# A change to a kernel

A Trainium2 kernel in raw Bass. Each change is traced through the code before it is run; then its result is given, and at the end why.

## The inputs

From the reference program:

~~~python
D_MODEL = 1024
BATCH = 1
SEQ = 1024
DEPTH = 1
CTX_LEN = 256
GRID_W = 64
FOURIER_GROUPS = 4
FOURIER_GROUP_DIM = 128
FOURIER_WIDTH = FOURIER_GROUPS * FOURIER_GROUP_DIM
MLA_HEADS = 8
QK_NOPE_DIM = 64
QK_ROPE_DIM = 32
V_HEAD_DIM = 64
Q_LORA_RANK = 256
KV_LORA_RANK = 128
MIX_WIDTH = FOURIER_WIDTH + MLA_HEADS * V_HEAD_DIM
KV_COL = FOURIER_WIDTH + Q_LORA_RANK
IN_WIDTH = FOURIER_WIDTH + Q_LORA_RANK + KV_LORA_RANK + QK_ROPE_DIM
D_FF = -(-8 * D_MODEL // (3 * 256)) * 256
ROPE_BASE = 10000.0
NORM_EPS = 1e-6
Q_BLOCK = 128
CHUNK = 64
BAND_PREV = 8
BAND = (BAND_PREV + 1) * CHUNK
REL_CLIP = 256
N_REL = REL_CLIP + CHUNK
W_A = D_MODEL // 2
HEAD_A = 64
H_A = W_A // HEAD_A
W_B = D_MODEL // 2
HEAD_B = 64
H_B = W_B // HEAD_B
DECAY_LORA = 64
A_LORA = 64
GATE_LORA = 128
D_FF_2 = 4 * D_MODEL
ATT_COLS = 3 * W_A
RWKV_COLS = 3 * W_B + DECAY_LORA + A_LORA + GATE_LORA
GATE_COLS = 2 * D_MODEL
IN_COLS = ATT_COLS + RWKV_COLS + GATE_COLS
RMS_EPS = 1e-6
def setup_inputs(seed=0):
    out = dict(first_inputs(seed))
    for name, value in second_inputs(seed + 1).items():
        if name != "x":
            out[name + "_2"] = value
    return out
def setup_inputs(seed=0):
    import zlib
    import numpy as np
    out = dict(_drawn_inputs(seed))
    spreads = {}
    factors = {'ctx': 2.764, 'g_q_a': 6.383, 'a0_2': 2.76}
    for name, (base, spread) in spreads.items():
        noise = np.random.default_rng([zlib.crc32(name.encode()), seed]).standard_normal(out[name].shape)
        drawn = base * np.exp(spread * noise) if base else spread * noise
        out[name] = __import__('jax').numpy.asarray(drawn.astype(out[name].dtype))
    for name, factor in factors.items():
        out[name] = (out[name] * factor).astype(out[name].dtype)
    return out
~~~

## The kernel

This version passes the check below. Parts that the changes do not touch are left out, as marked.

~~~python
from contextlib import ExitStack
import numpy as np
import concourse.bass as bass
from concourse import mybir
F32 = mybir.dt.float32
F32R = mybir.dt.float32r
ALU = mybir.AluOpType
ACT = mybir.ActivationFunctionType
AX = mybir.AxisListType
KB = 1024
BASE = 16512
EPS = 1e-6
# ... lines 13 to 79 left out
class Engine:
    def __init__(self, kernel, op, name):
        self.k, self.op, self.name, self.seen, self.sent, self.own = kernel, op, name, {}, {}, None
    def event(self, name, *events, step=1):
        self.own = events[0]
        return self.k.number(name, events, step)
# ... lines 86 to 91 left out
    def wait_ge(self, *events):
        for event in events:
            if event is None:
                continue
            if isinstance(event, list):
                self.wait_ge(*event)
                continue
            name, n = self.k.events.get(event, (None, 0)) if self.k.counting else self.k.events[event]
            if n > self.seen.get(name, 0):
                self.seen[name] = n
                self.op.wait_ge(self.k.sem(name), n)
class Kernel:
# ... lines 104 to 118 left out
        for event in events:
# ... lines 120 to 133 left out
    def settle(self, group, b):
        before = self.tenant[b]
        self.tenant[b], self.bank_of[group] = group, b
        return b, None if before is None else ("read", before)
    def out(self, group, n=512, at=0, rows=slice(0, 128)):
        o = self.bank_of[group] * 512 + at
        return self.ps[rows, o:o + n]
# ... lines 141 to 149 left out
    def stat(self, i, n=1):
        return self.ST[:, i % 64:i % 64 + n]
# ... lines 152 to 158 left out
def copy(e, out, src):
    return e.op.activation(out, src, ACT.Copy) if e is e.k.act else e.op.tensor_copy(out, src)
class Turn:
    def __init__(self, k, name, XN, nt, ready, dst):
        self.k, self.name, self.XN, self.ready, self.dst = k, name, XN, ready, dst
# ... lines 164 to 170 left out
    def tile_tensor(self, e, g, c, lo=0, hi=8):
# ... lines 172 to 175 left out
        for j in range(self.step):
            t = g * self.step + j
            e.wait_ge(self.ready(t))
            x = e.op.transpose(k.out(group, 128, 128 * j), self.XN[:, t, c * 128:(c + 1) * 128], k.cst("ident"))
        x.then_inc(*e.event(self.name + "_mm", ("mm", group)))
    def plain(self, e, scale, shift, g):
        for c in range(8):
            if (c % 2 == 0) == (e is self.k.act):
# ... lines 184 to 186 left out
                if e is self.k.act:
# ... lines 188 to 191 left out
class Stats:
    def __init__(self, k, name, junk):
        self.k, self.name, self.junk = k, name, junk
    def scalar(self, e, what, X, tiles, st):
        n = len(self.junk)
        for m, t in enumerate(tiles):
            if m and n == 1:
                e.wait_ge(("square", self.name, what, 0))
            x = e.op.activation(self.junk[t % n], X[:, t, :], ACT.Square, accum_out=st[:, m:m + 1])
# ... lines 201 to 206 left out
    def vector(self, e, what, st):
        e.wait_ge(("root", self.name, what))
        e.op.reciprocal(st, st).then_inc(*e.event(self.name + "_dve", ("rstd", self.name, what)))
        e.wait_ge(("rstd", self.name, what))
class Stream:
# ... lines 212 to 222 left out
    def ask(self, src, k, c, first, after=None):
# ... lines 224 to 226 left out
    def ask_at(self, place, sem, holder, src, k, c, first, after=None):
# ... lines 228 to 231 left out
    def add_halves(self, src, k, c, after=None):
# ... lines 233 to 267 left out
    def sync(self, e, upto):
        done = e.sent.get(self.name, 0)
        while done < len(self.asks) and self.asks[done][4] < upto:
# ... lines 271 to 273 left out
            if before is not None:
                e.wait_ge(("raw_done", self.name, before))
            elif n == 2:
# ... lines 277 to 287 left out
    def add(self, e, what, pair):
# ... lines 289 to 294 left out
        elif what == "s2":
            e.wait_ge(("raw", self.name, r1), ready("s1"))
            x = e.op.tensor_tensor(s2, s1, self.half(r1, 0), ALU.subtract)
        elif what == "s3":
# ... lines 299 to 314 left out
    def vector(self, e, upto):
        for s in self.ahead(e, upto, len(self.slots)):
            for x in self.lead.get(s, []):
                self.slot_sum(e, x)
            if isinstance(self.slots[s][0], int):
                n, j, last = self.slots[s]
                self.split(e, s, *([("raw_done", self.name, n)] if last and s not in self.kept else []))
                continue
            what, pair, sums = self.slots[s]
            if sums is not None:
                self.add(e, "s1", sums)
            if what == "s1":
                self.add(e, "s2", pair)
            if what == "a12":
                self.add(e, "s3", pair)
            self.split(e, s, *([("raw_done", self.name, pair[0])] if what == "s4" else [("raw_done", self.name, pair[1])] if what == "a22" else []))
            if what == "a12":
                self.add(e, "s4", pair)
class Split:
# ... lines 334 to 338 left out
    def tokens(self, c, t):
        s = slice(t % 4 * 128, t % 4 * 128 + 128)
        return self.high[t // 4][:, c, s], self.low[t // 4][:, c, s]
class RowsEnd:
    def __init__(self, k, name, Y, X, gain, XN, junk, norm, st):
        self.k, self.name, self.Y, self.X, self.gain, self.XN, self.junk, self.norm, self.st = k, name, Y, X, gain, XN, junk, norm, st
# ... lines 345 to 354 left out
    def take(self, e, cb, t, group):
        e.wait_ge(("squared", self.name, t, cb))
        c = slice(512 * cb, 512 * cb + 512)
# ... lines 358 to 379 left out
    def add(self, e, tp, *ready):
        half, X, Y = tp // 2, self.X, self.Y
        e.wait_ge(("rstd", self.name, half), *ready)
        for t in (2 * tp, 2 * tp + 1):
            e.wait_ge(*[("read", g) for g in self.groups(t)])
            s = self.parts(half, 0)[:, t % 4:t % 4 + 1]
            e.op.scalar_tensor_tensor(X[:, t, :], Y[:, t, :], s, X[:, t, :], ALU.mult, ALU.add).then_inc(
                *e.event(self.name + "_dve", ("x_row", self.name, t), *([("x", self.name, tp)] if t % 2 else [])))
    def x_square(self, e, tp):
        st = self.x_stat(tp)
        for m in range(2):
            t = 2 * tp + m
            e.wait_ge(("x_row", self.name, t), *([("x_squared", self.name, t - 1)] if t % 4 else [("squared", self.name, t + 3, cb) for cb in range(2)]))
            e.op.activation(self.junk, self.X[:, t, :], ACT.Square, accum_out=st[:, m:m + 1]).then_inc(
# ... lines 394 to 396 left out
    def x_norm(self, e, tp):
# ... lines 398 to 401 left out
        for m in range(2):
            t = 2 * tp + m
            e.wait_ge(("x_row", self.name, t))
            e.op.tensor_scalar(self.XN[:, t, :], self.X[:, t, :], st[:, m:m + 1], None, ALU.mult).then_inc(
# ... lines 406 to 412 left out
    def vector(self, e, half, n, x_in):
        if n == 0:
            self.sum(e, half)
        elif n == 1:
            self.rstd(e, half)
            self.add(e, 2 * half, x_in(2 * half))
        elif n == 2:
            self.add(e, 2 * half + 1, x_in(2 * half + 1))
        elif n in (3, 4) and self.norm:
            self.x_norm(e, 2 * half + n - 3)
    def sync(self, e, tp, dst, name):
        v = dst.rearrange("(t p) n -> p t n", p=128)
        e.wait_ge(("x", self.name, tp))
        e.op.dma_start(v[:, 2 * tp:2 * tp + 2, :], self.X[:, 2 * tp:2 * tp + 2, :]).then_inc(*e.load(f"{name}{tp}", ("stored", self.name, tp)))
    def stored(self):
        return [("stored", self.name, tp) for tp in range(4)]
def fence(e, n):
# ... lines 430 to 432 left out
    if e is e.k.pe:
# ... lines 434 to 447 left out
class Rows:
# ... lines 449 to 463 left out
    def tensor(self, e, ready, middle):
        k, w = self.k, self.stream.name
        for i, (half, cb) in enumerate(self.steps):
            groups = self.groups(half, cb)
            free = [k.settle(group, 4 * (i % 2) + j)[1] for j, group in enumerate(groups)]
            for p in range(self.n):
# ... lines 470 to 473 left out
                for j, group in enumerate(groups):
# ... lines 475 to 480 left out
                    elif used:
                        x.then_inc(*e.event(self.name + "_mm", *used))
    def evict(self, e, i):
        for group in self.groups(*self.steps[i]):
            _, cb, t = group
            if e is self.k.act:
# ... lines 487 to 501 left out
    def vector(self, e, middle, x_in):
        for i in range(4):
            for p in range(self.n):
                self.stream.vector(e, self.slot[i, p] + self.stream.SLOTS)
                if (i, p) in self.marks:
                    self.end.vector(e, 0, self.marks[i, p], x_in)
                if (i, p) in self.middle_at:
                    middle(e, self.middle_at[i, p])
            self.evict(e, i)
        self.stream.vector(e, self.upto + 8)
        for n in range(self.end.PORTIONS):
            self.end.vector(e, 1, n, x_in)
    def sync(self, e, x_back=None):
        self.stream.sync(e, self.at + 8)
        for i in range(4):
            for p in range(self.n):
                self.stream.sync(e, self.slot[i, p] + self.stream.SLOTS + 4)
                if (i, p) == (1, 0) and x_back is not None:
# ... lines 520 to 523 left out
        for tp in (2, 3):
            self.end.sync(e, tp, *self.store)
class Down:
# ... lines 527 to 538 left out
        self.kept_left = k.sb("S", [128, 512 * made], 0)
# ... lines 540 to 564 left out
    def add_right(self, what, g, part, w, lead):
# ... lines 566 to 571 left out
        elif sums:
# ... lines 573 to 601 left out
    def tensor(self, e, middle):
        k, w = self.k, self.stream.name
        for i, what in enumerate(self.ORDER):
            groups = [self.group(what, j) for j in range(4)]
            free = [("p1_copied", self.name, j) if what == "p6" else k.settle(group, self.BANKS[what] + j)[1] for j, group in enumerate(groups)]
            for g, part in enumerate(self.parts):
# ... lines 608 to 611 left out
                for j, group in enumerate(groups):
# ... lines 613 to 619 left out
                    elif used:
# ... lines 621 to 623 left out
        before = None
# ... lines 625 to 638 left out
    def evict_vector(self, e, what):
        name = self.name
        for j in range(4):
# ... lines 642 to 649 left out
            elif what == "p7":
# ... lines 651 to 664 left out
        elif what == "p3":
            for j in range(4):
                self.by_gain(e, 1, 4 + j)
        elif what == "p2":
# ... lines 669 to 683 left out
    def vector(self, e, middle, x_in):
        for i, what in enumerate(self.ORDER):
            for g in range(len(self.parts)):
                self.stream.vector(e, self.slot[i, g] + self.stream.SLOTS)
                if (i, g) == (0, 1):
                    self.up.last_sums(e)
                if (i, g) in self.marks:
                    self.end.vector(e, 0, self.marks[i, g], x_in)
                if (i, g) in self.middle_at:
                    middle(e, self.middle_at[i, g])
            self.evict_vector(e, what)
        self.stream.vector(e, self.upto + 8)
        for n in range(self.end.PORTIONS):
            self.end.vector(e, 1, n, x_in)
# ... lines 698 to 709 left out
        for tp in (2, 3):
            self.end.sync(e, tp, *self.store)
class Operand:
    def __init__(self, k, name, XN, before, scale, shift, first, middle, far):
        self.k, self.name, self.XN, self.before, self.scale, self.shift = k, name, XN, before, scale, shift
# ... lines 715 to 725 left out
    def tensor(self, e, g, tiles=range(8), lo=0, hi=8):
        k = self.k
        for c in tiles:
# ... lines 729 to 731 left out
            for j in range(4):
                t = g * 4 + j
                e.wait_ge(("xn", self.before.name, t))
                x = e.op.transpose(k.out(group, 128, 128 * j), self.XN[:, t, c * 128:(c + 1) * 128], k.cst("ident"))
            x.then_inc(*e.event(self.name + "_mm", ("mm", group)))
    def take(self, e, g, c):
# ... lines 738 to 741 left out
        if e is self.k.act:
# ... lines 743 to 796 left out
        before = None
# ... lines 798 to 803 left out
    def term(self, e, x, c):
# ... lines 805 to 820 left out
        elif x == "t2":
# ... lines 822 to 826 left out
class Seven:
# ... lines 828 to 880 left out
    def out(self, b):
        return self.block[b][0][:, :]
# ... lines 883 to 895 left out
        before = self.block[b][1]
# ... lines 897 to 910 left out
    def tensor(self, e):
        k, w = self.k, self.stream.name
        for what, i, a in self.work:
# ... lines 914 to 917 left out
            elif what == "in":
# ... lines 919 to 952 left out
    def scalar(self, e):
        before = None
        for q, (what, i, a) in enumerate(self.work):
# ... lines 956 to 959 left out
            if what == "in":
                self.whole_scalar(e, i, a)
                if self.terms(what, i, a) is not None:
# ... lines 963 to 969 left out
            elif what == "p2":
# ... lines 971 to 979 left out
    def vector(self, e):
        for q, (what, i, a) in enumerate(self.work):
            if what == "turn":
                self.operand.second_vector(e)
                continue
            self.stream.vector(e, self.upto(q))
            for b in self.sums_at(what, i):
                self.sum_block(e, b)
            if what == "in":
                self.whole_vector(e, i, a)
                if self.terms(what, i, a) is not None:
                    self.operand.terms_vector(e, self.terms(what, i, a))
            elif what in ("p6", "p7", "p4"):
                if q == len(self.work) - 1:
                    self.before_last(e)
                e.wait_ge(("product", self.name, what, i))
                self.sums(e, what, i)
    def sums(self, e, what, i):
# ... lines 998 to 1006 left out
        elif what == "p7":
# ... lines 1008 to 1058 left out
class Hidden:
# ... lines 1060 to 1074 left out
    def sums_at(self, what, i):
        j = self.pair_done(i - 1) if i else None
        return [(x, j) for x in self.AT.get(what, ())] if j is not None and what != "in" else []
# ... lines 1078 to 1172 left out
class Attend:
# ... lines 1174 to 1190 left out
    def on_act(self, c):
        return self.bias is not None or c == 4
# ... lines 1193 to 1210 left out
    def tensor(self, e, scores, extra):
# ... lines 1212 to 1230 left out
        for i, turns, ahead in self.beats():
            parts = scores(ahead) if ahead is not None else []
# ... lines 1233 to 1247 left out
    def wait_value_place(self, e, i):
        if i == self.SECOND_BANK + 1:
            e.wait_ge(("read", self.k.tenant[self.PVB[1]]))
        elif i:
            e.wait_ge(("value_read", self.name, i - 1 if i <= self.SECOND_BANK else i - 2))
    def copy_turn(self, e, i, c):
# ... lines 1254 to 1258 left out
        x = e.op.activation(o, s, ACT.Copy) if e is self.k.act else e.op.tensor_copy(o, s)
        x.then_inc(*e.event(f"{self.name}_turn_{e.name}", ("turned", self.name, n)))
    def order(self, e, soft, values, extra):
        for i, turns, ahead in self.beats():
            parts = self.parts(ahead) if ahead is not None else 0
            for n in range(max(len(turns), parts)):
                if n < len(turns) and (e is self.k.act) == self.on_act(turns[n]):
# ... lines 1266 to 1272 left out
    def exponential(self, e, i):
        n = self.width(i)
        e.wait_ge(("max", self.name, i), ("turn", self.name, i - 2, "last") if i >= 2 else None)
        e.op.activation(self.P[i % 2][:, 0:n], self.Sb[i % 2][:, 0:n], ACT.Exp, bias=self.k.stat(2 * i), scale=1.0, accum_out=self.k.stat(2 * i + 1)).then_inc(
            *e.event(self.name + "_exp", ("exp", self.name, i)))
    def biased(self, e, i):
# ... lines 1279 to 1284 left out
        e.op.tensor_reduce(self.k.stat(2 * i), self.Sb[i % 2][:, 0:n], AX.X, ALU.max, negate=True).then_inc(
# ... lines 1286 to 1288 left out
    def vector(self, e, extra):
        def values(i):
            h, t = self.items[i]
            sm = self.k.stat(2 * i + 1)
            o = self.value_place(i)
            e.wait_ge(("exp", self.name, i))
            e.op.reciprocal(sm, sm).then_inc(*e.event(self.name + "_soft", ("over_sum", self.name, i)))
            e.wait_ge(("over_sum", self.name, i), ("value", self.name, i))
            e.op.tensor_scalar(self.O[:, t, h * 64:(h + 1) * 64], o, sm, None, ALU.mult).then_inc(*e.event(self.name + "_soft", ("value_read", self.name, i)))
        self.order(e, lambda i: self.biased(e, i), values, extra)
# ... lines 1299 to 1307 left out
class Mix:
    def __init__(self, k):
# ... lines 1310 to 1312 left out
        self.XN = k.sb("XN", [128, 8, 1024], 124)
        self.XC2 = k.sb("XC2", [128, 2, 1024], 183)
        self.AR = k.sb("AR", [128, 2048], 164)
# ... lines 1316 to 1324 left out
        self.rows = [k.sb("BG", [128, 2, 1024], o) for o in (183, 191)]
# ... lines 1326 to 1330 left out
        self.turn_x = Turn(k, "turn_x", self.XN, 8, lambda t: ("xn0", t), lambda c, g: self.plain[g][:, c, :])
        self.stats_c, self.stats_x = Stats(k, "norm_c", [self.XC2[:, t, :] for t in range(2)]), Stats(k, "norm_x", [self.XN[:, t, :] for t in range(8)])
# ... lines 1333 to 1340 left out
    def w_split(self, e, i, m):
        columns = slice(128 * m, 128 * m + (64 if (i, m) == (8, 1) else 128))
        src, (hi, lo) = self.weight(i)[:, :, columns], self.w_part(i, columns)
        e.wait_ge(("ring", i))
        if e is self.k.act:
            e.wait_ge({8: None, 9: ("mm", ("turn_x", 1, 7))}.get(i, ("mm", ("kr", "ctx"))))
            e.op.activation(hi, src, ACT.Copy).then_inc(*e.event("ada_act", ("w_in_high", i, m)))
        else:
            e.wait_ge(("w_in_high", i, m))
            e.op.tensor_tensor(lo, src, hi.bitcast(F32), ALU.subtract).then_inc(*e.event("ada_dve", ("w_in_low", i, m)))
    def x_take(self, e, g, c):
        group = ("turn_x", g, c)
        o, src = self.plain[g][:, c, :], self.k.out(group)
        e.wait_ge(("mm", group))
        if e is self.k.act:
            x = e.op.activation(o, src, ACT.Identity, scale=self.scale_x(c), bias=self.shift_x(c))
        else:
            x = e.op.tensor_scalar(o, src, self.scale_x(c), self.shift_x(c), ALU.mult, ALU.add)
        x.then_inc(*e.event(f"turn_x_{e.name}", ("read", group)))
    def x_split(self, e, g, p):
        s = slice(2 * p, 2 * p + 2)
        src, (hi, lo) = self.plain[g][:, s, :], [t[:, s, :] for t in self.x[g]]
        e.wait_ge(("read", ("turn_x", g, 2 * p)), ("read", ("turn_x", g, 2 * p + 1)))
        if e is self.k.act:
            e.op.activation(hi, src, ACT.Copy).then_inc(*e.event("ada_act", ("x_high", g, p)))
        else:
            e.wait_ge(("x_high", g, p))
            e.op.tensor_tensor(lo, src, hi.bitcast(F32), ALU.subtract).then_inc(*e.event("ada_dve", ("x_low", g, p)))
    def ctx_split(self, e):
        hi, lo = [t[:, :, :] for t in self.ctx]
        e.wait_ge(*[("read", ("turn_c", 0, c)) for c in range(8)])
        if e is self.k.act:
            e.wait_ge(("mm", ("turn_x", 1, 7)))
            e.op.activation(hi, self.ctx_plain[:, :, :], ACT.Copy).then_inc(*e.event("ada_act", "ctx_high"))
        else:
            e.wait_ge("ctx_high")
            e.op.tensor_tensor(lo, self.ctx_plain[:, :, :], hi.bitcast(F32), ALU.subtract).then_inc(*e.event("ada_dve", "ctx_low"))
    def parts(self, e):
        first = 0 if e is self.k.act else 1
        for g in range(2):
            self.x_take(e, g, first)
            for p in range(4):
                if p < 3:
# ... lines 1384 to 1390 stand in the diff
        if e is k.act:
            e.wait_ge("ctx")
            self.stats_c.scalar(e, 0, self.XC, (0, 1), k.stat(0, 2))
            return
        self.stats_c.vector(e, 0, k.stat(0, 2))
        e.wait_ge("ctx")
        for t in range(2):
            e.op.tensor_scalar(self.XC2[:, t, :], self.XC[:, t, :], k.stat(t), None, ALU.mult).then_inc(*e.event("ada_dve", ("xcn", t)))
    def ctx_parts(self, e):
        self.turn_c.plain(e, self.scale_c, self.shift_c, 0)
        self.ctx_split(e)
        self.w_split(e, 8, 1)
    def sync_weight(self, e, i):
        if i >= 5:
            e.wait_ge(("ring_used", i - 5))
        o = self.ring[i % 5][:, :] if i < 8 else self.weight(i)
        e.op.dma_start(o, self.asks[i]).then_inc(*e.load(f"ring{i % 5}", ("ring", i)))
    def sync(self, e):
        k = self.k
        e.op.dma_start(k.CO[:, :], k.d["cols"]).then_inc(*e.load("cols", "cols"))
        for i in range(8):
            self.sync_weight(e, i)
            if i == 4:
# ... lines 1414 to 1421 stand in the diff
        for n, (i, h, src) in enumerate(self.late):
            if n == 0:
                e.wait_ge(("ring_used", 7))
            if n == 1:
                e.wait_ge(("mm", ("turn_c", 0, 7)))
            if n >= 3:
                e.wait_ge(("late_used", n - 3))
            e.op.dma_start(self.late_ring[n % 3][:, :], src).then_inc(*e.load(f"mod{n % 3}", ("late", n)))
        e.wait_ge(("late_used", 15))
        for j in range(2):
            for q in range(2):
                e.op.dma_start(self.rows[j][:, q, :], d["rows"][2 * j + q:2 * j + q + 1, :].broadcast_to([128, 1024])).then_inc(
                    *e.load(f"gain{j}{q}", ("late_row", j, q)))
    def tensor(self, e):
        k = self.k
        for q in range(4):
            k.bank(("ada", q))
        row = lambda q: k.out(("ada", q), rows=slice(0, 2))
        e.wait_ge("silu")
        for i in range(8):
            e.wait_ge(("ring", i))
            for q in range(4):
                x = mm(e, row(q), k.SC[:, 2 * i:2 * i + 2], self.ring[i % 5][:, 512 * q:512 * q + 512], i == 0, i == 7)
                if i == 7 and q < 3:
                    x.then_inc(*e.event("ada_mm", ("mm", ("ada", q))))
            x.then_inc(*e.event("ada_mm", ("ring_used", i), *([("mm", ("ada", 3))] if i == 7 else [])))
        k.bank("ada_columns")
        e.wait_ge("consts")
        for m in range(16):
            e.wait_ge(("read", ("ada", m // 4)))
            x = mm(e, k.out("ada_columns", 2, 2 * m), self.AR[0:2, m * 128:(m + 1) * 128], k.cst("ident")[0:2, 0:2], True, True)
        x.then_inc(*e.event("ada_mm", ("mm", "ada_columns")))
        self.turn_x.tensor(e, 0)
    def scalar(self, e):
        k = self.k
        e.wait_ge("cols")
        e.op.activation(k.SC[:, :], k.vec("c", 0, 16), ACT.Silu).then_inc(*e.event("ada_act", "silu"))
# ... lines 1459 to 1482 stand in the diff
        e.op.tensor_tensor(k.MC[:, 0:32], k.out("ada_columns", 32), k.vec("b_mix", 0, 32), ALU.add).then_inc(
            *e.event("ada_dve", "mix_shift", ("read", "ada_columns")))
        e.wait_ge("mix_shift")
        e.op.scalar_tensor_tensor(k.G1[:, 0:16], k.MC[:, 16:32], 1.0, k.vec("g_mix", 0, 16), ALU.add, ALU.mult).then_inc(*e.event("ada_dve", "mix_gain"))
    def late_vector(self, e, upto):
        k = self.k
        for n, (i, h, _) in enumerate(self.late[:upto]):
            if n < e.sent.get("late", 0):
                continue
            e.wait_ge(("late", n))
            for j in range(2):
                o, w = self.late_sum[2 * h + j][:, :], self.late_ring[n % 3][:, j * 1024:(j + 1) * 1024]
                s = k.SC[:, 2 * i:2 * i + 1]
                if i == 0:
                    x = e.op.tensor_scalar(o, w, s, None, ALU.mult)
                else:
                    e.wait_ge(("late_sum", 2 * h + j, i - 1))
                    x = e.op.scalar_tensor_tensor(o, w, s, o, ALU.mult, ALU.add)
                x.then_inc(*e.event("ada_dve", ("late_sum", 2 * h + j, i), *([("late_used", n)] if j else [])))
        e.sent["late"] = max(upto, e.sent.get("late", 0))
    def late_tensor(self, e):
        k = self.k
        for j, q in ((0, 0), (1, 3)):
            for a, b in HALVES:
                bank, free = k.bank(("late_row", j, a))
                e.wait_ge(free, ("late_sum", q, 7))
                mm(e, k.out(("late_row", j, a)), k.cst("ones"), self.late_sum[q][:, a:b], True, True).then_inc(*e.event("ada_mm", ("mm", ("late_row", j, a))))
        bank, free = k.bank("late_col")
        e.wait_ge(free, ("late_sum", 1, 7), ("late_sum", 2, 7))
        for m in range(16):
            x = mm(e, k.out("late_col", 1, m), self.late_sum[1 + m // 8][:, m % 8 * 128:(m % 8 + 1) * 128], k.cst("ones")[:, 0:1], True, True)
        x.then_inc(*e.event("ada_mm", ("mm", "late_col")))
    def late_end(self, e):
        k = self.k
        for j, dst in enumerate((k.GP, k.GF)):
            e.wait_ge(("late_row", j, 0), ("late_row", j, 1), ("mm", ("late_row", j, 0)), ("mm", ("late_row", j, 512)))
            for a, b in HALVES:
                e.op.tensor_tensor(dst[:, a:b], k.out(("late_row", j, a)), self.rows[j][:, 0, a:b], ALU.add).then_inc(
                    *e.event("ada_dve", ("read", ("late_row", j, a))))
            e.wait_ge(("read", ("late_row", j, 0)), ("read", ("late_row", j, 512)))
            e.op.tensor_tensor(dst[:, :], dst[:, :], self.rows[j][:, 1, :], ALU.mult).then_inc(*e.event("ada_dve", ("row_gain", j)))
        e.wait_ge(("mm", "late_col"))
        e.op.tensor_tensor(k.MC[:, 32:48], k.out("late_col", 16), k.vec("b_ffn", 0, 16), ALU.add).then_inc(*e.event("ada_dve", "ffn_shift", ("read", "late_col")))
        e.wait_ge("ffn_shift")
        e.op.scalar_tensor_tensor(k.G1[:, 16:24], k.MC[:, 40:48], 1.0, k.vec("g_ffn", 0, 8), ALU.add, ALU.mult).then_inc(*e.event("ada_dve", "ffn_gain"))
class Project:
# ... lines 1529 to 1549 left out
    def sync(self, e):
        k, d, mix = self.k, self.k.d, self.mix
        for i in range(9, 12):
            mix.sync_weight(e, i)
# ... lines 1554 to 1578 left out
    def product(self, e, n, c):
        k, mix = self.k, self.mix
        group, i, m0, of, a, b = self.groups[n]
        w, src = mix.w_part(i, slice(m0, m0 + 128)), mix.x[a // 512] if of == "x" else mix.ctx
# ... lines 1583 to 1594 left out
    def copied(self, e, n, which):
# ... lines 1596 to 1599 left out
        copy(e, self.place(group, a, b), self.k.out(group, b - a)).then_inc(*e.event(f"proj_{e.name}", ("read", group)))
    def scalar(self, e):
        self.copied(e, 0, 0)
        for m in range(2):
            self.mix.w_split(e, 9, m)
        self.mix.ctx_parts(e)
        for n in range(2, len(self.groups)):
            self.copied(e, n, 0)
            if n in self.SPLIT:
                for m in range(2):
                    self.mix.w_split(e, self.SPLIT[n], m)
# ... lines 1611 to 1616 left out
    def vector(self, e):
        for m in range(2):
            self.mix.w_split(e, 9, m)
        self.copied(e, 1, 1)
        self.mix.ctx_parts(e)
        for n in range(2, len(self.groups)):
            self.copied(e, n, 1)
            if n in self.SPLIT:
                for m in range(2):
                    self.mix.w_split(e, self.SPLIT[n], m)
            if n in self.LATE:
                self.mix.late_vector(e, self.LATE[n])
            if n in self.SUM:
                self.latent.vector(e, self.SUM[n])
            if n == 14:
                self.mix.late_end(e)
            if n == 15:
                self.fourier.maps_copy(e, 1)
            if n == 6:
                self.rotary_ctx(e)
            if n in (12, 13):
                self.rotary(e, {12: 0, 13: 512}[n])
            if n == 16:
                self.attention.rows_vector(e)
# ... lines 1641 to 1650 left out
    def rotary_ctx(self, e):
        group = ("kr", "ctx")
        e.wait_ge(("mm", group), ("mm", ("turn_x", 1, 7)))
        e.op.tensor_copy(self.KC[64:96, :], self.k.out(group, 256, 0, slice(64, 96))).then_inc(*e.event("proj_dve", ("read", group)))
def rope(e, p, group, dst, a, b, name, sum_event, *read_events, psum=None):
    src = (lambda lo, hi: p.k.out(group, b - a, 0, slice(lo, hi))) if psum is None else psum
# ... lines 1657 to 1690 left out
    def vector(self, e, n):
        k = self.k
        what, T, D, a, b, ready, ids = self.parts[n]
        o = k.out(("latent", n), b - a)
        e.wait_ge(("lat_rstd", n), *ready)
        for j, t in enumerate(T):
            s = t[:, a:b]
            x = e.op.scalar_tensor_tensor(s, s, k.vec("g_q", j) if what == "q" else k.vec("g_kv", 0), o, ALU.mult, ALU.mult)
        x.then_inc(*e.event("latent_dve", ("read", ("latent", n))))
class Fourier:
# ... lines 1701 to 1715 left out
    def maps_copy(self, e, i):
        e.wait_ge(("mm", ("wcs", i)), ("lat_sum", 6))
        copy(e, self.WCS[:, :, i, :], self.k.out(("wcs", i)).rearrange("p (g n) -> p g n", g=4)).then_inc(
# ... lines 1719 to 1763 left out
    def vector(self, e):
        k = self.k
        for what, g in self.order:
            pq = self.PQ[g % 2]
            for t in range(4) if what == "pq" else ():
                group = ("pq", g, t)
                e.wait_ge(("tm", g, t), ("mm", ("dft", g - 2, 1, 1)) if g >= 2 else None)
                e.op.tensor_tensor(pq[:, 0, t, :], k.out(group, 256), self.TM[t % 2][:, :], ALU.add)
                e.op.tensor_tensor(pq[:, 1, t, :], k.out(group, 256), self.TM[t % 2][:, :], ALU.subtract).then_inc(*e.event("four_dve", ("read", group)))
                yield
            for par in range(2) if what == "dft" else ():
                n, ac = 257 - par, self.AC[par]
                group = ("dft", g, par, 1)
                if par == 0:
                    dst1, dst2, s = self.catF[:, g, 0:513:2], self.catF[:, g, 1022:512:-2], 1
                else:
                    dst1, dst2, s = self.catF[:, g, 1:512:2], self.catF[:, g, 1023:512:-2], 0
                e.wait_ge(("read", ("dft", g, par, 0)), ("mm", group))
                e.op.tensor_tensor(dst1, ac[:, 0:n], k.out(group, n), ALU.add)
                e.op.tensor_tensor(dst2, ac[:, s:256], k.out(group, 256 - s, s), ALU.subtract).then_inc(*e.event("four_dve", ("read", group)))
                yield
                yield
class FirstAttention:
# ... lines 1787 to 1828 left out
    def side(self, job, a=0, b=512, rows=slice(0, 128)):
        o = self.side_bank(job) * 512
        return self.k.ps[rows, o + a:o + b]
    def bank(self, b, n=512, rows=slice(0, 128)):
        return self.k.ps[rows, b * 512:b * 512 + n]
    def values_at(self, h):
        return (slice(0, 64), slice(64, 128)) if h % 2 == 0 else (slice(64, 128), slice(0, 64))
# ... lines 1836 to 1838 left out
    def sync(self, e):
# ... lines 1840 to 1846 left out
        for tp in range(4):
            e.op.dma_start(self.k.X[:, 2 * tp:2 * tp + 2, :], xv[:, 2 * tp:2 * tp + 2, :]).then_inc(*e.load(f"x{tp}", ("x_here", tp)))
# ... lines 1849 to 1918 left out
    def side_tensor(self, e, job):
# ... lines 1920 to 1924 left out
        if what == "k":
            a, b = self.KEYS[i]
            e.wait_ge("w_k")
            x = mm(e, self.side(job, 0, b - a, slice(0, 64)), self.wk[:, h * 64:(h + 1) * 64], self.p.kv[:, a:b], True, True)
        elif what == "q":
# ... lines 1930 to 1932 left out
        elif what == "v":
# ... lines 1934 to 1936 left out
        else:
            e.wait_ge(("shift", h, i))
            for t in range(4):
                x = mm(e, self.side(job, t * 128, t * 128 + 128, slice(96, 97)), self.NX[:, h % 2, 4 * i + t:4 * i + t + 1], self.k.cst("ident"), True, True)
# ... lines 1941 to 1974 left out
    def side_scalar(self, e, job):
        what, h, i = job
        e.wait_ge(("side", *job))
        if what == "k":
            a, b = self.KEYS[i]
            e.op.activation(self.K[h % 2][0][0:64, a:b], self.side(job, 0, b - a, slice(0, 64)), ACT.Copy).then_inc(*e.event("att_act", ("k_high", h, i)))
        elif what == "q":
            e.wait_ge(("q_low", h - 1, i) if h else None)
            e.op.activation(self.queries(h, i)[0][0:64, :], self.side(job, rows=slice(0, 64)), ACT.Copy).then_inc(*e.event("att_act", ("q_psum", h, i)))
        elif what == "v":
            e.op.activation(self.v_place(self.V[h % 2][0], h, i), self.v_side(h, i, 0), ACT.Copy).then_inc(*e.event("att_act", ("v_high", h, i)))
            e.op.activation(self.v_place(self.V1[h % 2], h, i), self.v_side(h, i, 1), ACT.Copy).then_inc(*e.event("att_act", ("v_whole", h, i)))
        else:
            s = slice(i * 512, (i + 1) * 512)
            e.op.activation(self.Q[h % 2][0][96:97, s], self.side(job, rows=slice(96, 97)), ACT.Copy).then_inc(*e.event("att_act", ("row_high", h, i)))
# ... lines 1990 to 1994 left out
        rows, sums = self.values_at(h)
# ... lines 1996 to 2025 left out
    def vector(self, e):
        self.ones(e, 1)
        self.query_zero(e, 1)
        for n in range(self.FIRST, self.STEPS + 1):
            self.step_vector(e, n)
# ... lines 2031 to 2053 left out
    def max_vector(self, e, chunk):
# ... lines 2055 to 2057 left out
        e.op.tensor_reduce(self.NM[:, h % 2, t, i:i + 1], self.bank(self.MAX + self.chunks.index(chunk) % 2, b - a), AX.X, ALU.max, negate=True).then_inc(
            *e.event("att_dve", ("max", h, t, i)))
        if i == 2 and t % 4 == 3:
            s = slice(t - 3, t + 1)
            e.wait_ge(("max", h, t, 2))
            e.op.tensor_reduce(self.NX[:, h % 2, s], self.NM[:, h % 2, s, :], AX.X, ALU.min).then_inc(*e.event("att_dve", ("shift", h, t // 4)))
    def side_vector(self, e, what, h, i):
        if what == "k":
# ... lines 2066 to 2068 left out
            e.op.tensor_tensor(lo, self.side((what, h, i), 0, b - a, slice(0, 64)), hi.bitcast(F32), ALU.subtract).then_inc(*e.event("att_dve", ("k_low", h, i)))
        elif what == "q":
            s = slice(i * 512, (i + 1) * 512)
# ... lines 2072 to 2074 left out
            e.op.tensor_tensor(R, self.side((what, h, i), rows=slice(96, 128)), turn[96:128, s], ALU.mult).then_inc(*e.event("att_dve", ("q_sin", h, i)))
            e.op.tensor_tensor(Q, self.side((what, h, i), rows=slice(64, 96)), turn[64:96, s], ALU.mult).then_inc(*e.event("att_dve", ("q_cos", h, i)))
            e.wait_ge(("q_cos", h, i))
            e.op.tensor_tensor(Q, Q, R, ALU.add).then_inc(*e.event("att_dve", ("q_turned", h, i)))
        elif what == "v":
# ... lines 2080 to 2099 left out
class FirstOut:
    def __init__(self, k, four, att, stream):
        self.k, self.four, self.att, self.cat = k, four, att, att.cat
        att.after = self
        self.Y = k.sb("Y", [128, 8, 1024], 171)
        junk = k.sb("SQJ", [128, 1024], 203)[:, :]
        self.end = RowsEnd(k, "out1_end", self.Y, k.X, k.GP[:, :], self.Y, junk, True, 0)
        self.rows = Rows(k, "out1", self.cat, k.d["w_out"], self.Y, self.end, (k.d["spill"], "store"), stream)
# ... lines 2108 to 2113 left out
    def beside(self, e, n):
        scalar = e is self.k.act
# ... lines 2116 to 2119 left out
        elif m in (12, 14, 16, 18):
# ... lines 2121 to 2134 left out
    def vector(self, e, middle):
        e.wait_ge(("value", self.att.STEPS - 1), ("low_o", 14))
        for c in range(4):
            self.four_low(e, 1, c)
        self.att.over_sum(e, 15, 0, 512)
        self.att.quotient(e, 15, self.att.T_last)
        self.rows.stream.vector(e, self.rows.at + 6)
        self.att.unit_low(e, 15, self.att.T_last)
        self.rows.vector(e, middle, lambda tp: ("x_here", tp))
    def sync(self, e):
        self.rows.sync(e)
class Feed:
    def __init__(self, k, name, before, XN, ups, down, kind, scale, shift, hidden, X2, store, stream, norm):
        self.k = k
        operand = Operand(k, name + "_h", XN, before, scale, shift, 32, 64, 0)
# ... lines 2150 to 2152 left out
        self.before = before
# ... lines 2154 to 2160 left out
    def vector(self, e, middle):
        self.up.vector(e)
        self.down.vector(e, middle, lambda tp: ("x_back", self.up.name, tp))
# ... lines 2164 to 2166 left out
    def x_back(self, e, tp):
        v = self.k.d["spill"].rearrange("(t p) n -> p t n", p=128)
        e.wait_ge(("product", self.up.name, "p4", self.up.pairs - 1), *self.before.stored())
        e.op.dma_start(self.end.X[:, 2 * tp:2 * tp + 2, :], v[:, 2 * tp:2 * tp + 2, :]).then_inc(*e.load(f"x{tp}", ("x_back", self.up.name, tp)))
class SecondIn(Plain):
    TILES = (*range(8, 14), *range(8), *range(14, 42))
    SPLIT = 4
    def __init__(self, k, before, XN, stream):
        operand = Operand(k, "in2_h", XN, before, lambda c: k.vec("g2_mix", c), None, 0, 32, 64)
# ... lines 2176 to 2223 left out
    def from_bank(self, e, b, group):
# ... lines 2225 to 2230 left out
        else:
            x = copy(e, o, src)
# ... lines 2233 to 2280 left out
    def load_head(self, e, h, parts=range(6)):
        q, keys = h // 2, 4 + h // 2
        e.wait_ge(*self.kept(q), *self.kept(keys))
        for n in parts:
            m = (q, 42 + q, keys, keys, 42 + keys, 42 + keys)[n]
            rows, src = slice(64 * (n % 2), 64 * (n % 2) + 64), slice(64 * (h % 2), 64 * (h % 2) + 64)
# ... lines 2287 to 2299 left out
    def values_copy(self, e, m):
        g = 0 if e is self.k.act else 1
        group = ("turn_v", m, g)
        e.wait_ge(("mm", group))
        copy(e, self.V[:, 4 * g:4 * g + 4, m * 128:(m + 1) * 128], self.k.out(group).rearrange("p (u n) -> p u n", u=4)).then_inc(
# ... lines 2305 to 2309 left out
class Mixer:
# ... lines 2311 to 2314 left out
        into.after = self
# ... lines 2316 to 2421 left out
    def columns_of(self, j):
        return slice(512 * (j % 2), 512 * (j % 2) + 512)
# ... lines 2424 to 2580 left out
    def chunk_tensor(self, e, j, s):
        k, th = self.k, j % 2
        A16, N16, R1, R2m, Ak, Arb, Ark, A2, N2, Xm, RHS, Yv, Rv, Z = self.mats[s]
        rows = slice(64 * s, 64 * s + 64)
        name = lambda what: ("chunk", j, s, what)
        fm = lambda t, u: t[rows, (4 * th + u) * 128:(4 * th + u + 1) * 128]
        def tm(t, u, part=slice(0, 128)):
# ... lines 2588 to 2665 left out
        for h in range(2):
            part = slice(64 * h, 64 * h + 64)
# ... lines 2668 to 2682 left out
    def chunk_scalar(self, e, j, s):
        k, th = self.k, j % 2
        A16, N16, R1, R2m, Ak, Arb, Ark, A2, N2, Xm, RHS, Yv, Rv, Z = self.mats[s]
        rows, c0 = slice(64 * s, 64 * s + 64), th * 512
# ... lines 2687 to 2732 left out
    def chunk_vector(self, e, j, s):
        k, th = self.k, j % 2
        A16, N16, R1, R2m, Ak, Arb, Ark, A2, N2, Xm, RHS, Yv, Rv, Z = self.mats[s]
        rows, c0 = slice(64 * s, 64 * s + 64), th * 512
# ... lines 2737 to 2743 left out
        def added(what, dst, plus, before=None):
# ... lines 2745 to 2811 left out
    def leave_tensor(self, e, j):
# ... lines 2813 to 2816 left out
        for i in range(8):
            c = 8 * (j % 2) + i
            if c in self.chunks(j):
# ... lines 2820 to 2822 left out
                for part in (0, 64):
                    x = mm(e, k.out(group, 64, 0, slice(part, part + 64)), self.MT[part:part + 64, c * 64:(c + 1) * 64], self.STt[part:part + 64, c, :], True, True)
# ... lines 2825 to 2829 left out
        for c in range(8 * (j % 2), 8 * (j % 2) + 8):
            for part in (0, 64):
                x = mm(e, k.out(group, 64, c % 8 * 64, slice(part, part + 64)), self.STt[part:part + 64, c, :], self.R2[part:part + 64, c * 64:(c + 1) * 64], True, True)
# ... lines 2833 to 2879 left out
                e.op.tensor_tensor(self.STt[:, c + 1, :], k.out(group, 64), self.NN[:, c * 64:(c + 1) * 64], ALU.add).then_inc(
                    *e.event("chunk_dve", ("state", j, c + 1), ("read", group)))
            yield
        e.wait_ge(("mm", ("yt", j)))
        e.op.tensor_tensor(Yt[:, :], k.out(("yt", j)), self.Y0[:, sl], ALU.add).then_inc(*e.event("mix_dve", ("read", ("yt", j))))
        yield
        yield
        e.wait_ge(("mm", ("mean", j)), ("read", ("yt", j)))
        e.op.scalar_tensor_tensor(yc[:, :], k.out(("mean", j)), -1.0 / 64, Yt[:, :], ALU.mult, ALU.add).then_inc(*e.event("mix_dve", ("read", ("mean", j))))
        yield
        yield
        yield
        yield
        yield
        yield
        e.wait_ge(("group_rstd", j), ("read", ("mean", j)))
        e.op.tensor_tensor(yc[:, :], yc[:, :], Yt[:, :], ALU.mult).then_inc(*e.event("mix_dve", ("normed", j)))
        yield
        yield
        e.wait_ge(("affine", j))
        e.op.tensor_tensor(yc[:, :], yc[:, :], BV, ALU.add).then_inc(*e.event("mix_dve", ("with_bonus", j)))
        yield
        e.wait_ge(("mm", ("gate_mm", j)), ("with_bonus", j))
        e.op.tensor_tensor(self.ybT[:, hp, sl], yc[:, :], k.out(("gate_mm", j)), ALU.mult).then_inc(*e.event("mix_dve", ("read", ("gate_mm", j))))
        yield
    def turn_copies(self, e, which):
        for g in range(2):
            for c in range(4):
                if (4 * g + c) % 2 == which:
                    group = ("turn_ya", g, c)
                    e.wait_ge(("mm", group))
                    copy(e, self.yaT[:, c, g * 512:(g + 1) * 512], self.k.out(group)).then_inc(*e.event(f"mix_{e.name}", ("read", group)))
    def first(self, e):
        k, into, attend = self.k, self.into, self.attend
        if e is k.pe:
            into.values_tensor(e, 0)
            e.wait_ge(*[("read", k.tenant[b]) for b in range(3)])
            attend.first_tensor(e, self.scores)
        else:
            into.values_copy(e, 0)
            for i in range(2):
                attend.exponential(e, i) if e is k.act else attend.biased(e, i)
    def beside(self, e, begin, values):
# ... lines 2923 to 2929 stand in the diff
        e.wait_ge(*[("read", self.k.tenant[b]) for b in range(3, 6)])
        beside = self.begin_tensor(e, 6, 8)
        self.attend.tensor(e, self.scores, self.beside(e, beside, self.into.values_tensor))
        together(beside)
        fence(e, "att2")
        heads_tensor(self.k, e, "turn_ya", self.O)
        fence(e, "ya")
        for j in range(self.UNITS):
            behind = [self.leave_tensor(e, j - 1)] if j else []
            ahead = [later(self.enter_tensor(e, j + 1), 7)] if j + 1 < self.UNITS else []
            together(*behind, *[self.chunk_tensor(e, j, s) for s in range(2)], *ahead)
        e.mark(("end", "chunks", e.name))
        together(self.leave_tensor(e, self.UNITS - 1), self.gates.first_tensor(e))
    def scalar(self, e):
        beside = self.begin_scalar(e)
        self.attend.scalar(e, self.beside(e, beside, self.into.values_copy))
        together(beside)
        fence(e, "att2")
        self.turn_copies(e, 0)
        fence(e, "ya")
        for j in range(self.UNITS):
            behind = [self.leave_scalar(e, j - 1)] if j else []
            ahead = [later(self.enter_scalar(e, j + 1), 7)] if j + 1 < self.UNITS else [self.gates.ahead(e)]
            together(*[self.chunk_scalar(e, j, s) for s in range(2)], *behind, *ahead)
        e.mark(("end", "chunks", e.name))
        together(self.leave_scalar(e, self.UNITS - 1), self.gates.first_scalar(e))
    def vector(self, e):
        e.op.memset(self.STt[:, 0, :], 0.0).then_inc(*e.event("mix_dve", "state_0"))
        e.wait_ge(*self.into.kept(self.into.tile(self.into.pairs - 2, 1)))
        beside = self.begin_vector(e)
        self.attend.vector(e, self.beside(e, beside, self.into.values_copy))
        together(beside)
        e.wait_ge(*self.into.all_stored())
        fence(e, "att2")
        self.turn_copies(e, 1)
        fence(e, "ya")
        for j in range(self.UNITS):
            behind = [self.leave_vector(e, j - 1)] if j else []
            ahead = [later(self.enter_vector(e, j + 1), 7)] if j + 1 < self.UNITS else [self.gates.ahead(e)]
            together(*behind, *[self.chunk_vector(e, j, s) for s in range(2)], *ahead)
        e.mark(("end", "chunks", e.name))
        together(self.leave_vector(e, self.UNITS - 1), self.gates.first_vector(e))
class Gates:
# ... lines 2973 to 3033 left out
    def product(self, e, n, half=None):
# ... lines 3035 to 3040 left out
        for c in range(4) if half is None else range(2 * half, 2 * half + 2):
# ... lines 3042 to 3053 left out
    def ahead(self, e):
        split, split_map = (self.y_high, self.map_high) if e is self.k.act else (self.y_low, self.map_low)
# ... lines 3056 to 3115 left out
    def vector(self, e):
        self.y_low(e, 1, 3, 512)
        for n in range(13, 16):
            self.first_branch(e, n)
        for g in range(16):
            self.second_branch(e, g)
            if g in (0, 4, 8):
                self.map_low(e, 5 + g // 4)
            if g:
                self.low(e, g - 1)
            if 2 <= g < 8:
                self.stream.vector(e, self.at + g - 1)
        self.low(e, 15)
class SecondOut:
    def __init__(self, k, gates, stream):
# ... lines 3131 to 3133 left out
        self.end = RowsEnd(k, "out2_end", self.Y, k.X, k.GP[:, :], self.Y, junk, True, 0)
        self.rows = Rows(k, "out2", gates.MG, k.d["w_out2"], self.Y, self.end, (k.d["spill"], "store"), stream)
# ... lines 3136 to 3140 left out
    def vector(self, e, middle):
        e.wait_ge("gp2", "gf2")
        self.rows.vector(e, middle, lambda tp: ("x_again", tp))
    def sync(self, e):
        self.rows.sync(e, self.x_again)
    def x_again(self, e):
        v = self.k.d["spill"].rearrange("(t p) n -> p t n", p=128)
        for tp in range(4):
            e.op.dma_start(self.k.X[:, 2 * tp:2 * tp + 2, :], v[:, 2 * tp:2 * tp + 2, :]).then_inc(*e.load(f"x{tp}", ("x_again", tp)))
class Program:
    def __init__(self, k):
# ... lines 3152 to 3160 left out
        k.X = k.sb("X", [128, 8, 1024], 0)
# ... lines 3162 to 3203 left out
    def vector(self, e):
        self.mix.vector(e)
        self.project.vector(e)
        beside(self.fourier.vector(e), self.attention.ahead_vector(e), 4)
        self.attention.vector(e)
        self.out1.vector(e, self.feed1.up.first_vector)
        self.feed1.vector(e, self.in2.first_vector)
        self.in2.vector(e)
        self.mixer.vector(e)
        self.gates.vector(e)
        fence(e, "gates")
        self.out2.vector(e, self.feed2.up.first_vector)
        self.feed2.vector(e, lambda e, n: None)
# ... lines 3217 to 3277 left out
    rows = lambda v: v.reshape(-1, 128)
# ... lines 3279 to 3319 left out
~~~

## The check

Each version is built for the chip and then run in the instruction-level simulator with its race detector on. The run must end, and the outputs must be finite and agree with the reference within bounds. A version can fail by a data race, a semaphore race, a deadlock, NaN or inf, wrong values, a read of memory that it has not written, or a refusal by the build. The simulator fills memory that was never written with NaN and refuses most reads of bytes that still belong to an earlier tile. The race detector takes semaphore waits and drains, with what follows from them, as order. Queue order serves between TensorE's matmuls and transposes, except in the row-tile case below; on another engine it does not order a compute instruction's write after an earlier compute instruction's read, whatever the distance. It also counts as data races, when nothing orders them, two engines on one PSUM bank and 32-partition quadrant, reads included; two matmuls from different row tiles of one tiling mode into one bank and quadrant; and two Pool instructions in which different Q7 cores both read or both write the same 16 partitions, the cores being counted from each operand's start partition. A wait on an engine's compute instruction covers its earlier compute instructions. Most reads of SBUF or PSUM bytes last written under another tensor's name are refused, padding included.

## Change 1, to the kernel above

~~~diff
--- before.py
+++ after.py
@@ -1384,7 +1384,9 @@
                     self.x_take(e, g, 2 * p + 2 + first)
                 self.x_split(e, g, p)
             if g == 0:
-                self.w_split(e, 8, 0)
+                if e is not self.k.act:
+                    for tp in (2, 3):
+                        self.norm_x(e, tp)
                 self.norm_ctx(e)
     def norm_ctx(self, e):
         k = self.k
@@ -1414,8 +1416,9 @@
                 e.op.dma_start(k.CN[:, :], k.d["consts"]).then_inc(*e.load("consts", "consts"))
         xv = k.d["x"].rearrange("(t p) n -> p t n", p=128)
         for tp in range(4):
+            if tp == 2:
+                self.sync_weight(e, 8)
             e.op.dma_start(k.X[:, 2 * tp:2 * tp + 2, :], xv[:, 2 * tp:2 * tp + 2, :]).then_inc(*e.load(f"x{tp}", ("x_in", tp)))
-        self.sync_weight(e, 8)
         e.op.dma_start(self.XC[:, :, :], k.d["ctx"].rearrange("(t p) n -> p t n", p=128)).then_inc(*e.load("ctx", "ctx"))
     def sync_late(self, e):
         k, d = self.k, self.k.d
@@ -1459,24 +1462,28 @@
         e.wait_ge("consts")
         e.op.activation(self.one[:, :], k.eps(0), ACT.Sqrt)
         for tp in range(4):
+            if tp == 2:
+                self.w_split(e, 8, 0)
             e.wait_ge(("x_in", tp))
             self.stats_x.scalar(e, tp, k.X, (2 * tp, 2 * tp + 1), k.stat(2 + 2 * tp, 2))
         e.wait_ge("mix_gain")
         self.parts(e)
     def vector(self, e):
         k = self.k
-        for tp in range(4):
-            if tp == 1:
-                for q in range(4):
-                    e.wait_ge(("mm", ("ada", q)))
-                    copy(e, self.AR[0:2, 512 * q:512 * q + 512], k.out(("ada", q), rows=slice(0, 2))).then_inc(*e.event("ada_dve", ("read", ("ada", q))))
-            if tp == 2:
-                self.gains(e)
-            self.stats_x.vector(e, tp, k.stat(2 + 2 * tp, 2))
-            e.wait_ge(("x_in", tp))
-            for t in (2 * tp, 2 * tp + 1):
-                e.op.tensor_scalar(self.XN[:, t, :], k.X[:, t, :], k.stat(2 + t), None, ALU.mult).then_inc(*e.event("ada_dve", ("xn0", t)))
+        self.norm_x(e, 0)
+        for q in range(4):
+            e.wait_ge(("mm", ("ada", q)))
+            copy(e, self.AR[0:2, 512 * q:512 * q + 512], k.out(("ada", q), rows=slice(0, 2))).then_inc(*e.event("ada_dve", ("read", ("ada", q))))
+        self.norm_x(e, 1)
+        self.w_split(e, 8, 0)
+        self.gains(e)
         self.parts(e)
+    def norm_x(self, e, tp):
+        k = self.k
+        self.stats_x.vector(e, tp, k.stat(2 + 2 * tp, 2))
+        e.wait_ge(("x_in", tp))
+        for t in (2 * tp, 2 * tp + 1):
+            e.op.tensor_scalar(self.XN[:, t, :], k.X[:, t, :], k.stat(2 + t), None, ALU.mult).then_inc(*e.event("ada_dve", ("xn0", t)))
     def gains(self, e):
         k = self.k
         e.wait_ge("cols", ("mm", "ada_columns"))
@@ -2923,7 +2930,7 @@
         def extra(i):
             if 1 <= i <= 3:
                 values(e, i)
-            elif i > 3:
+            elif i > 3 and i % 2 == 0:
                 next(begin, None)
         return extra
     def tensor(self, e):
~~~

### Trace

1. The diff, in order.
   - `parts`: after the g=0 loop, `w_split(e, 8, 0)` goes. VectorE instead runs `norm_x(2)` and `norm_x(3)` there, touching XN and X tiles 4..7 and stats 6..9.
   - `sync`: `sync_weight(e, 8)` moves from after the four x loads to between x1 and x2 (semaphore `ring3`).
   - `scalar`: `w_split(e, 8, 0)` runs before the statistics of tp=2.
   - `vector`: the loop is unrolled. `norm_x(0)`, four copies to AR, `norm_x(1)`, `w_split(8, 0)`, `gains`, `parts`.
   - `norm_x`: the old loop body under a new name.
   - `beside`: `next(begin, None)` runs only for even i above 3.

2. Queue of loads. The order is now cols, weights 0..4, consts, weights 5..7, x0, x1, weight 8, x2, x3, ctx. Could weight 8 block x2 for ever? `sync_weight` with i=8 waits `("ring_used", 3)`. That event is raised by PE after its four products with weight 3, which need `silu` and `("ring", 3)`. Both precede any use of x. Weight 7 already waited on `("ring_used", 2)`, so the new wait is one step later on the same PE chain. The wait always ends.

3. Semaphore `ring3`. Its increments are weight 3, then weight 8. Can both be in flight? Weight 8 issues after `ring_used 3`, and PE raised that after waiting for weight 3's full count. The Trainium skill's DMA page warns that two DMAs in flight on one semaphore can fill each other's count; here the first has landed. The x loads use x0..x3, one each in this phase, so moving weight 8 between them mixes no counts.

4. ScalarE order: silu, the `consts` wait, Sqrt, statistics 0 and 1, `w_split(8, 0)`, statistics 2 and 3, `mix_gain`, `parts`. `w_split` waits `("ring", 8)`; its table entry for 8 is `None`, so there is no other wait. The source is weight 8, just landed. Nothing here depends on VectorE, so `("w_in_high", 8, 0)` arrives.

5. VectorE order and the cycle question. `norm_x(0)` waits `("root", ..., 0)`, from ScalarE's first statistics. The copies of q=0..3 wait `("mm", ("ada", q))`. `norm_x(1)` needs root 1, raised before ScalarE's new split. `w_split` then waits `w_in_high`. `gains` waits `("mm", "ada_columns")`, which needs the four AR reads, already issued. `mix_gain` follows, and ScalarE meets its wait only after statistics 3, which wait only on loads and on its own work. No loop closes.

6. Does PE starve for XN? `turn_x.tensor(e, 0)` waits `self.ready(t)` for t = g*step + j. With `plain[g]` 512 wide and four 128-column transposes per group, g=0 takes t=0..3. These are `xn0` 0..3, from `norm_x(0)` and `norm_x(1)`, before `parts`. For g=1, t=4..7 come from `norm_x(2)` and `norm_x(3)`, issued after the g=0 takes and splits but before `norm_ctx` and before `x_take(1, 1)`.

   In the g=0 part VectorE waits on `("mm", ("turn_x", 0, c))` and on `x_high`. ScalarE's `x_high` p waits on `read` of columns 2p and 2p+1; the odd one was taken by VectorE before its own split. The last trip, p=3, reads columns 6 and 7, taken at p=2. No wait in this half names `xn0` 4..7. Both engines reach the end of g=0.

7. Statistics held longer. Stats 6..9 now stay live across the g=0 part. `norm_ctx` uses `k.stat(0, 2)`, slots 0 and 1. `stats_x.scalar` writes slots 2+2tp and up, so tp=3 is 8 and 9. None is rewritten before `norm_x(3)` reads it. The squares for t=4..7 go to XN tiles 4..7 as junk; VectorE overwrites them after the root wait, which covers those earlier ScalarE instructions. `x_in` waits moved with the reads into `norm_x`.

8. X tiles 4..7 held longer. X lies at 0 to 32 KB of its offsets. Does anything written in the g=0 part lie there? The writes are `plain[0]`, `self.x[0]` high and low. For `plain[0]` the earlier order gives evidence: ScalarE's `x_take(0, 0)` waited on `mix_gain` and on a transpose of tiles 0..3, neither of which covered VectorE's reads of tiles 4..7 that followed `gains`. An overlap of that take's write with them would already have been a race. For `x[0]` the earlier `x_high` was ordered after the norms through VectorE's odd takes, so this argument does not reach it. Its placement is in omitted lines; no fault can be shown from the printed ones.

9. The target of `w_split(8, 0)`. ScalarE used to write `hi` after `mix_gain`, therefore after all ring products; now it knows `ring_used 3` only through ring 8. Would `hi` lie on a ring slot still read by PE? `w_part` is omitted too. The wait table gives 8 `None` where 9 waits for the last XN transpose and later ones for `("kr", "ctx")`, so the parts of 8 are the one place marked as free with no predecessor. The `lo` write on VectorE follows all `ada` products and `w_in_high`. Nothing printed makes the early write collide.

10. PSUM. `x_take` and the AR copies read the same banks in the same dependency order; `norm_x` touches SBUF only. VectorE's four 2-partition AR copies keep their place between `norm_x` 0 and 1. No new bank pair appears.

11. `beside`. The same `extra` serves PE, ScalarE and VectorE, all keyed on i. Trips i=1..3 call `values`; i=4 advances `begin`, i=5 does nothing, i=6 advances it. Could one engine's begin step wait on a peer's step placed behind a later score? All three shift alike, so step n sits at the same item on every engine, and successive steps are farther apart, which loosens cross-step waits. Steps left over run in `together(beside)`, printed on all three engines before `fence(e, "att2")`. `begin_tensor(e, 6, 8)` is called with the bounds 6 and 8 while the score and value banks waited for before it are 0..5. No begin work is dropped.

12. Weighing. Waits are all satisfiable, semaphore order keeps its shape, the arithmetic is unchanged, and every moved read has its producer earlier. The riskiest access is VectorE's late read of X tiles 4..7 after `x[0]` is written. `e.wait_ge(("x_in", tp))` inside `norm_x` secures its source, and the old unordered write of `x_take(0, 0)` rules out an overlap with column 0 of `plain[0]`, while the place of the other columns, of `x[0]` and of weight 8's parts stays unprinted. The forecast is a pass, with that layout as the remaining doubt.

Verdict before the run: it passes the check (chance of passing: 69 in 100).

### Result

The version failed with a data race.

~~~text
RaceCondition: Single-core race (core 0)
READ(G1_54) without proper synchronization with prior op WRITE(G1_54) which is DVE instruction #13, but this READ is only synchronized with DVE instructions through #12.
Prior Instruction I-22268 : DVE TensorScalarPtr wait:S[ada_dve]>=10 out=[dt.float32@G1_54_set:[[32, 128], [1, 16]]] in=[dt.float32@MC_52_set+16:[[64, 128], [1, 16]], 1, dt.float32@CO_50_set+64:[[165, 128], [1, 16]]] op0=AluOpType.add reverse0=False op1=AluOpType.mult reverse1=False apply_transpose=False is_tensor_scalar_addr=False is_scalar_tensor_tensor=True is_tensor_tensor_scan=False negate_second_output=False  update:S[ada_dve]++1
Current Instruction I-22270 : DVE TensorScalarPtr wait:S[turn_x_mm]>=2 out=[dt.float32@hTp_71_set+512:[[4096, 128], [1, 512]]] in=[dt.float32@ps_set+3072:[[4096, 128], [1, 512]], dt.float32@G1_54_set+2:[[32, 128], [1, 1]], dt.float32@MC_52_set+2:[[64, 128], [1, 1]]] op0=AluOpType.mult reverse0=False op1=AluOpType.add reverse1=False apply_transpose=False is_tensor_scalar_addr=False is_scalar_tensor_tensor=False is_tensor_tensor_scan=False negate_second_output=False  update:S[turn_x_dve]++1
~~~

## Trying a fix

The message names a VectorE read of `G1` that is ordered only through VectorE instruction #12. Instruction #13, the `scalar_tensor_tensor` in `gains`, writes `G1[:, 0:16]` and raises `"mix_gain"`. Counting gives two reciprocals plus eleven `ada_dve` events: four `xn0`, four AR reads, `w_in_low`, `mix_shift`, `mix_gain`. The write itself waits `ada_dve>=10`, which is `mix_shift`. The current instruction is `x_take(e, 0, 1)`; its own wait is `turn_x_mm>=2`, and it reads column 2 of `G1`. Formerly `norm_x`'s old body for tp=2 and 3 stood between them, and its `rstd` waits covered #13. Moving those norms into `parts` removed that cover. VectorE needs a wait for `"mix_gain"` before `parts`, as `scalar` has; there, one wait serves every take and leaves the norms where the change put them.

~~~diff
--- before.py
+++ after.py
@@ -1478,4 +1478,5 @@
         self.w_split(e, 8, 0)
         self.gains(e)
+        e.wait_ge("mix_gain")
         self.parts(e)
     def norm_x(self, e, tp):
~~~

`"mix_gain"` is `ada_dve` 11, raised by the write itself, so the wait orders #13 before every later `G1` read on VectorE. It depends only on work already issued there, so it closes no cycle, and it adds no increment. The remaining risks are faults hidden so far: the place of `x[0]` against the later reads of X tiles 4..7, and `begin` steps that now run only on even trips above 3. A pass is more likely. Chance of passing: 75 in 100.

The patched version failed with a data race.

~~~text
PsumBankConflict: PSUM bank conflict (core 0): PE WRITE(ps) and the earlier DVE READ(ps) both use PSUM bank 7, partitions 0-31, and nothing orders them: the earlier instruction is DVE instruction #2049 and engine PE is only synchronized with DVE instructions through #2047. Two engines may not access one 2048-byte PSUM bank within the same 32-partition quadrant at the same time, reads included and whether or not their bytes overlap (here partitions 0-127 on DVE and 0-127 on PE): the bank is one single-ported RAM per partition and the hardware does not arbitrate. On trn2 the NEFF runs to completion and NRT reports TRAINIUM_NC_ERROR_TYPE_PSUM_COLLISION (NRT_EXEC_COMPLETED_WITH_ERR, code 1004), a colliding read can return corrupted data and a colliding Activation or DVE write is mostly dropped; measured for every pairing of a PE write, an Activation read or write and a DVE read or write in one block, clean across quadrants and across banks. Order the two with a semaphore wait, or put them on different banks. (neuron-cc's scheduler fences such pairs, in a pass concourse does not run; Tile
~~~

### A second try, on top of the first

The first fault is gone: the `G1` race no longer shows, and another that it hid does. The new message, cut after "Tile", has PE write PSUM bank 7 while VectorE instruction #2049 reads it; PE knows VectorE only through #2047. `begin_tensor(e, 6, 8)` works with the bounds 6 and 8, so bank 7 is likely its own. Of the change's lines only `elif i > 3 and i % 2 == 0:` moves work against that bank. It advances `begin` on half the trips, and, where any remain, the steps left run back to back in `together(beside)`, past the waits of the attention's scores and before `fence(e, "att2")`. Those waits likely ordered PE's reuse of bank 7, as the lost `rstd` waits had ordered `G1`. A repair can bring that order back. The waits of the `begin` steps stand in left-out lines, so one step per trip is restored; the other lines of the change stay.

~~~diff
--- before.py
+++ after.py
@@ -2932,5 +2932,5 @@
             if 1 <= i <= 3:
                 values(e, i)
-            elif i > 3 and i % 2 == 0:
+            elif i > 3:
                 next(begin, None)
         return extra
~~~

With `elif i > 3:` every engine again interleaves `begin` with the attention as in the passing kernel, so PE should meet the same waits before each write to bank 7. The edit adds no wait, event or tensor, hence no changed count, and it restores the spacing of the passing kernel, which closed no cycle. The moved norms, weight 8's load and split, and the `"mix_gain"` wait stay; the run got past the `G1` read with them. The small doubt is a race attributed to the wrong phase. Chance of passing: 92 in 100.

The patched version passed the check.

The run confirms that restoring `elif i > 3:` cures the bank 7 conflict beside the `"mix_gain"` wait; the patched version was not run on a chip. It gives up the change's spacing of `begin`. Whether the fault lay on the alternate trips or in `together(beside)` cannot be told from the print, since those lines of `begin` are left out. The second try's "only `elif i > 3 and i % 2 == 0:` moves work against that bank" and its "the steps left run back to back" rested on the same lines. The run shows that the conflict needed the respacing, but not that steps were left over.

## Why change 1 failed

Before the change, `stats_x.vector` for tp=2 protected the take: it waits on its own later reciprocal, `("rstd", self.name, what)`, and a wait on an engine's compute instruction covers its earlier compute instructions. The transposes that the take waits for need `xn0` 0..3, not the gains.

The Trainium skill's VectorE page has the deciding rule: the drain does not make a same-engine read-after-write safe, and a [P,1] scalar read by the next operation was stale in every trial. A chip would likely be harmed when the transpose wait is already met; not run.

The second fault falls under the rule of the Trainium skill's PSUM page: two engines on one bank and 32-partition quadrant must be ordered, a read against a write included, whichever bytes they touch. With one `begin` step on each trip above 3 that order was there; with a step on every other trip it was not. The `begin` steps that use the bank stand in left-out lines.

The trace in hindsight. No step visited VectorE's own read of G1. Step 5 says "`mix_gain` follows, and ScalarE meets its wait only after statistics 3". It tests whether waits end, and never asks who makes VectorE wait for `mix_gain`. Step 12 then says "semaphore order keeps its shape", which is false, and its "every moved read has its producer earlier" looks only at moved reads, while the read of G1 stayed and the wait before it moved.

For this fault the printed code was enough. `scalar` has `e.wait_ge("mix_gain")` before `self.parts(e)`; the changed `vector` had none there. `x_take` and `Stats.vector` print their waits.

Step 11 looked at `beside` for waits that never end, for bank numbers and for dropped work. It concluded that wider spacing "loosens cross-step waits", and did not ask whether a `begin` step leaned for its order on a wait met in a particular attention trip. The run showed bank 7 unordered, and the patched version, with the old spacing, passed. The printed lines could raise that doubt but not settle it, since the steps of `begin` are left out. Step 10, on PSUM, left `beside` out, and step 12's "semaphore order keeps its shape" is false for bank 7 too.

To carry over. When a change moves work out from between a VectorE write and a later VectorE read of the same bytes, look for a wait inside the moved work that ordered the two, whether on the engine's own instruction or on another engine's that follows the write, above all where the read is a [P,1] scalar operand. When it respaces interleaved work, ask likewise which waits of the neighbouring work ordered its PSUM banks.
